# A change to a kernel

A Trainium2 kernel in raw Bass for eight cores. Each change is traced through the code before it is run; then its result is given, and at the end why.

## The inputs

From the reference program:

~~~python
D_MODEL = 1024
BATCH = 8
SEQ = 2048
DEPTH = 4
N_META = 16
EXPAND = 2
D_INNER = EXPAND * D_MODEL
POOL_WINDOWS = (2, 4, 8, 16)
N_POOL_GROUPS = len(POOL_WINDOWS)
POOL_GROUP = D_INNER // N_POOL_GROUPS
GLA_HEADS = 4
GLA_DK_TOTAL = D_INNER // 2
GLA_DK = GLA_DK_TOTAL // GLA_HEADS
GLA_DV = D_INNER // GLA_HEADS
GATE_RANK = 16
GATE_TAU = 16.0
CHUNK = 64
EPS = 1e-6
N_POOL_LAYERS = (DEPTH + 1) // 2
N_GLA_LAYERS = DEPTH // 2
GLA_IN = 2 * GLA_DK_TOTAL + 2 * D_INNER + GATE_RANK
kernel_name = "hybrid_pool_gla_meta_trunk"
def setup_inputs(seed: int = 0) -> dict:
    key = jax.random.key(seed)
    ks = jax.random.split(key, 16)
    f32 = jnp.float32
    nrm = lambda k, shape, s: jax.random.normal(k, shape, f32) * s
    return {
        "x": nrm(ks[0], (BATCH, SEQ, D_MODEL), 1.0),
        "meta": nrm(ks[1], (N_META, D_MODEL), 1.0),
        "final_norm": 1.0 + nrm(ks[2], (D_MODEL,), 0.02),
        "pool_norm": 1.0 + nrm(ks[3], (N_POOL_LAYERS, D_MODEL), 0.02),
        "pool_w_in": nrm(ks[4], (N_POOL_LAYERS, D_MODEL, 2 * D_INNER), D_MODEL ** -0.5),
        "pool_w_grp": nrm(ks[5], (N_POOL_LAYERS, N_POOL_GROUPS, POOL_GROUP, POOL_GROUP), POOL_GROUP ** -0.5),
        "pool_scale": 1.0 + nrm(ks[6], (N_POOL_LAYERS, D_INNER), 0.02),
        "pool_w_out": nrm(ks[7], (N_POOL_LAYERS, D_INNER, D_MODEL), D_INNER ** -0.5),
        "gla_norm": 1.0 + nrm(ks[8], (N_GLA_LAYERS, D_MODEL), 0.02),
        "gla_w_in": nrm(ks[9], (N_GLA_LAYERS, D_MODEL, GLA_IN), D_MODEL ** -0.5),
        "gla_w_gate2": nrm(ks[10], (N_GLA_LAYERS, GATE_RANK, GLA_DK_TOTAL), GATE_RANK ** -0.5),
        "gla_b_gate": nrm(ks[11], (N_GLA_LAYERS, GLA_DK_TOTAL), 0.1),
        "gla_head_norm": 1.0 + nrm(ks[12], (N_GLA_LAYERS, D_INNER), 0.02),
        "gla_w_out": nrm(ks[13], (N_GLA_LAYERS, D_INNER, D_MODEL), D_INNER ** -0.5),
    }
~~~

## The kernel

This version passes the check below. Parts that the changes do not touch are left out, as marked.

~~~python
from contextlib import ExitStack
import heapq
import numpy as np
import concourse.bass as bass
import concourse.mybir as mybir
from concourse.bass_utils import run_bass_kernel_spmd
F32 = mybir.dt.float32
BF16 = mybir.dt.bfloat16
AF = mybir.ActivationFunctionType
ALU = mybir.AluOpType
D = 1024
SEQ = 2048
NMETA = 16
L = SEQ + NMETA
NT = 17
DI = 2048
WINS = (2, 4, 8, 16)
GROUPS = (2, 3, 1, 0)
EPS = 1e-6
ENGS = ("pe", "act", "dve", "pool", "sp")
class Buf:
    __slots__ = ("name", "lw", "rd", "psum", "lo", "hi", "phase", "over")
    def __init__(self, name, psum=False, lo=None, hi=None, phase=None):
        self.name = name
        self.lw = None
        self.rd = []
        self.psum = psum
        self.lo, self.hi, self.phase = lo, hi, phase
        self.over = []
class Op:
    __slots__ = ("i", "eng", "fn", "deps", "dur", "tail", "sem", "bytes", "idx", "semval", "done", "prio", "users", "nd", "vc", "start", "tag", "chan")
class Prog:
    SEM = 120.0
    PE_SLACK = 400.0
    DMA_NS_PER_BYTE = 1.0 / 270.0
    DMA_FIX = 2200.0
    TR_FIX = 5000.0
    ROUNDS = 6
    def __init__(self):
        self.ops = []
        self.dsems = {}
        self.last_pe = None
    def _touch(self, op, reads, writes):
        deps = {}
        def need(o, raw):
            if o is None or o is op:
                return
            deps[o.i] = deps.get(o.i, False) or raw
        for b in reads:
            need(b.lw, True)
# ... lines 51 to 54 left out
            if b.psum:
                for r in b.rd:
                    if r.eng != op.eng:
                        need(r, False)
        for b in writes:
# ... lines 60 to 71 left out
        op.deps = deps
    def _new(self, eng, fn, reads, writes, dur, tail):
        op = Op()
        op.i = len(self.ops)
        op.eng, op.fn, op.dur, op.tail = eng, fn, dur, tail
        op.sem, op.bytes = None, 0
        op.prio = op.i
        self.ops.append(op)
        self._touch(op, reads, writes)
        if eng == "pe":
            self.last_pe = op
        return op
    def op(self, eng, fn, reads, writes, dur, tail=150.0):
        return self._new(eng, fn, reads, writes, dur, tail)
    def dma(self, queue, sem, fn, reads, writes, nbytes, chan="bulk", after=()):
        op = self._new(queue, fn, reads, writes, 1000.0 if queue == "pool" else 60.0, 0.0)
        op.sem, op.bytes, op.chan = sem, nbytes, chan
        for o in after:
            op.deps.setdefault(o.i, True)
        self.dsems.setdefault(sem, 0)
        return op
    def schedule(self):
        best = None
        for it in range(self.ROUNDS):
            self.list_schedule()
            if best is None or self.span < best[0]:
                best = (self.span, [o.prio for o in self.ops])
            self.deadlines()
        for o, p in zip(self.ops, best[1]):
            o.prio = p
        self.list_schedule()
    def deadlines(self):
        ops = self.ops
        late = [self.span] * len(ops)
        for o in reversed(ops):
            t = o.start if o.eng == "pe" else self.span
            for u in o.users if o.eng != "pe" else ():
                lat = 0.0 if o.eng == u.eng and o.sem is None else self.SEM
                fix = 0.0 if o.sem is None else (self.DMA_FIX if o.chan == "bulk" else self.TR_FIX) + o.bytes * self.DMA_NS_PER_BYTE
                t = min(t, late[u.i] - lat - o.tail - fix - (u.dur if u.eng != "pe" else 0.0))
            late[o.i] = t
        for o in ops:
            if o.eng in ("act", "dve", "pool"):
                o.prio = late[o.i] - o.dur
    def list_schedule(self):
        ops = self.ops
        for o in ops:
            o.users = []
            o.nd = len(o.deps)
            o.done = None
        for o in ops:
            for d in o.deps:
                ops[d].users.append(o)
        future = {e: [] for e in ENGS}
        ready = {e: [] for e in ENGS}
        free = {e: 0.0 for e in ENGS}
        order = {e: [] for e in ENGS}
        dma_free = {"bulk": 0.0, "tr": 0.0}
        def release(o):
            t = 0.0
            for d in o.deps:
                do = ops[d]
                lat = self.SEM + (self.PE_SLACK if o.eng == "pe" else 0.0)
                if do.eng == o.eng and do.sem is None:
                    lat = 0.0
                t = max(t, do.done + lat)
            heapq.heappush(future[o.eng], (t, o.prio, o.i))
        for o in ops:
            if o.nd == 0:
                release(o)
        left = len(ops)
        seq = []
        while left:
            best = None
            for e in ENGS:
                t = None
                if ready[e]:
                    t = free[e]
                elif future[e]:
                    t = max(free[e], future[e][0][0])
                if t is not None and (best is None or t < best[0]):
                    best = (t, e)
            t, e = best
            while future[e] and future[e][0][0] <= t:
                _, p, i = heapq.heappop(future[e])
                heapq.heappush(ready[e], (p, i))
            _, i = heapq.heappop(ready[e])
            o = ops[i]
            o.start = t
            free[e] = t + o.dur
            if o.sem is None:
                o.done = t + o.dur + o.tail
            else:
                s = max(t + o.dur, dma_free[o.chan])
                dma_free[o.chan] = s + o.bytes * self.DMA_NS_PER_BYTE
                o.done = dma_free[o.chan] + (self.DMA_FIX if o.chan == "bulk" else self.TR_FIX)
            order[e].append(o)
            seq.append(o)
            left -= 1
            for u in o.users:
                u.nd -= 1
                if u.nd == 0:
                    release(u)
        self.order = order
        self.seq = seq
        self.span = max(o.done for o in ops)
    def place(self):
        ops = self.ops
        cnt = {e: 0 for e in ENGS}
        dcount = {s: 0 for s in self.dsems}
        for e in ENGS:
            for o in self.order[e]:
                if o.sem is None:
                    cnt[e] += 1
# ... lines 186 to 193 left out
        for o in self.seq:
            k = known[o.eng]
            waits = {}
            for d, raw in sorted(o.deps.items(), reverse=True):
                do = ops[d]
                if do.sem is None:
                    if do.eng == o.eng == "pe":
                        continue
                    key, val = do.eng, do.idx
                else:
                    key, val = do.sem, do.semval
# ... lines 205 to 214 left out
            for key, val in waits.items():
                for d in o.deps:
                    do = ops[d]
                    dk = do.eng if do.sem is None else do.sem
                    if dk != key and dk in waits and do.vc.get(key, 0) >= val:
                        drop.append(key)
                        break
# ... lines 222 to 227 left out
            else:
                o.vc[o.sem] = o.semval
            self.q[o.eng].append((waits, o))
    def emit(self, nc, E):
        esem = {e: E(nc.semaphore("s_" + e)) for e in ENGS}
        dsem = {s: E(nc.semaphore("d_" + s)) for s in self.dsems}
        block = E(nc.Block())
        def replay(e, h):
            for waits, o in self.q[e]:
                for k, v in waits.items():
                    h.wait_ge(esem[k] if k in esem else dsem[k], v)
                ins = o.fn(h)
                if ins is None:
                    continue
                if o.sem is not None:
                    ins.then_inc(dsem[o.sem], 16)
                else:
                    ins.then_inc(esem[e], 1)
        @block.tensor
        def _(h):
            replay("pe", h)
        @block.scalar
        def _(h):
            replay("act", h)
        @block.vector
        def _(h):
            replay("dve", h)
        @block.gpsimd
        def _(h):
            replay("pool", h)
        @block.sync
        def _(h):
            replay("sp", h)
def host_consts():
# ... lines 262 to 271 left out
    c[:, 272:336] = inv.reshape(1, 64)
    return c
BLOCKS = [([0, 1], 0, 144)] + [([2 * k, 2 * k + 1], 144 + 256 * (k - 1), 256) for k in range(1, 8)] + [([16], 1936, 128)]
NB = len(BLOCKS)
def tile_col0(i):
    return 0 if i == 0 else NMETA + (i - 1) * 128
def free_n(ap):
    n = 1
    for s in ap.shape[1:]:
        n *= s
    return n
def build(n_layers=4):
    nc = bass.Bass("TRN2", target_bir_lowering=False)
    dt = lambda name, shape: nc.dram_tensor(name, shape, F32, kind="ExternalInput").ap()
# ... lines 286 to 295 left out
    out = nc.dram_tensor("out", [SEQ, D], F32, kind="ExternalOutput").ap()
    Yd = nc.dram_tensor("Yd", [16, 128, 2048], BF16, kind="Internal").ap()
    P = Prog()
    es = ExitStack()
    E = es.enter_context
    sb = lambda name, shape, dtype: E(nc.sbuf_tensor(name, shape, dtype))
# ... lines 302 to 314 left out
    half = sb("half", [128, 16], F32)
    ssb = sb("ssb", [128, NT], F32)
    rstd = sb("rstd", [128, NT], F32)
    rsm = sb("rsm", [128, 16], F32)
    msq = sb("msq", [128, 128], F32)
    msh = sb("msh", [128, 128], BF16)
    msl = sb("msl", [128, 128], BF16)
    psum = E(nc.psum_tensor("ps", [128, 8, 512], F32))
    PS = [psum[:, i, :] for i in range(8)]
    bank = [Buf("bank%d" % i, psum=True) for i in range(8)]
    hb = [[Buf("h0")]] + [[Buf("h%da" % i), Buf("h%db" % i)] for i in range(1, NT)]
    hnTb = [Buf("hnT%d" % i) for i in range(NT)]
    Wb = [Buf("W%d" % k) for k in range(8)]
    b_Ym = [Buf("Ym%d" % u) for u in range(4)]
    b_Yd = [[Buf("Yd%d_%d" % (i, u)) for u in range(4)] for i in range(16)]
    b_vec, b_gT = Buf("vec"), Buf("gT")
    b_stat = [Buf("stat%d" % i) for i in range(NT)]
    b_msq, b_mshl, b_rsm = Buf("msq"), Buf("mshl"), Buf("rsm")
    plan = [
        (0, [("Yra", 4096, BF16, [128, 16, 128])] + [("c%d" % k, 2048, BF16, [128, 8, 128]) for k in range(2)]),
        (8448, [("m0", 2048, F32, [128, 512]), ("m1", 2048, F32, [128, 512])]
         + [("c%d" % k, 2048, BF16, [128, 8, 128]) for k in range(2, 6)]),
        (23552, [("gbc", 4096, F32, [128, D]), ("hnb0", 2048, BF16, [128, D]), ("hnb1", 2048, BF16, [128, D])]),
        (32768, [("Yrc", 4096, BF16, [128, 16, 128])]),
        (40608, [("Yrb", 4096, BF16, [128, 16, 128])]),
        (0, [("SB", 4352, F32, [128, 4, 272]), ("Z0", 2048, BF16, [128, 4, 256]), ("Yt0", 2048, BF16, [128, 2, 4, 128]),
             ("SA", 4352, F32, [128, 4, 272]), ("Z1", 2048, BF16, [128, 4, 256]), ("Yt1", 2048, BF16, [128, 2, 4, 128]),
             ("U1", 4352, F32, [128, 4, 272]), ("ident", 256, BF16, [128, 128])]),
        (32768, [("U0", 4352, F32, [128, 4, 272])]),
        (40608, [("Wg", 4096, BF16, [128, 2048])]),
        (0, [("sz0", 2048, BF16, [128, 4, 256]), ("vb2", 1024, BF16, [128, 512]), ("kd1", 512, BF16, [128, 256]),
             ("kd2", 512, BF16, [128, 256]), ("am1", 256, BF16, [128, 128]), ("vb0", 1024, BF16, [128, 512]),
             ("y1", 1024, BF16, [128, 4, 128]), ("rb1", 512, F32, [128, 128]), ("kd0", 512, BF16, [128, 256]),
             ("gs0", 2048, F32, [128, 2, 256]), ("gs1", 2048, F32, [128, 2, 256]), ("S", 4096, F32, [128, 2, 512]),
             ("qe1", 1024, BF16, [128, 2, 256]), ("ke1", 1024, BF16, [128, 2, 2, 128]), ("Sb", 2048, BF16, [128, 2, 512]),
             ("vb1", 1024, BF16, [128, 512]), ("am0", 256, BF16, [128, 128]), ("y0", 1024, BF16, [128, 4, 128]),
             ("rb0", 512, F32, [128, 128]), ("sz1", 2048, BF16, [128, 4, 256]), ("tf", 2048, F32, [128, 4, 128]),
             ("o2", 1024, BF16, [128, 4, 128])]),
        (32768, [("glrT", 4128, BF16, [128, L]), ("Wglr", 512, BF16, [128, 8, 32]), ("wg2", 1024, BF16, [128, 512]),
                 ("el0", 32, F32, [128, 2, 2]), ("el1", 32, F32, [128, 2, 2]), ("el2", 32, F32, [128, 2, 2]), ("el3", 32, F32, [128, 2, 2]),
                 ("Eq", 2048, F32, [128, 2, 256]), ("Ek", 2048, F32, [128, 2, 256]),
                 ("qe0", 1024, BF16, [128, 2, 256]), ("ke0", 1024, BF16, [128, 2, 2, 128])]),
    ]
    A = {}
    tens = {}
    spots = []
    def spot(name, lo, hi):
        b = Buf(name, lo=lo, hi=hi)
        for c in spots:
            if b.lo < c.hi and c.lo < b.hi:
                b.over.append(c)
                c.over.append(b)
        return b
    top = 0
    for base, items in plan:
        fresh = []
        with ExitStack() as tmp:
            if base:
                tmp.enter_context(nc.sbuf_tensor("at%d" % len(spots), [128, base], mybir.dt.uint8))
            off = base
            for name, nbytes, dtype, shape in items:
                tens[name] = tmp.enter_context(nc.sbuf_tensor(name, shape, dtype))
# ... lines 377 to 392 left out
    T = tens
    def mm(reads, writes, lst, par=1.0):
        dur = 0.0
        for o_, l_, r_, st, sp_ in lst:
            dur += max(28.0, free_n(r_) / 2.4 + 2.5)
        def fn(e):
            ins = None
            for o_, l_, r_, st, sp_ in lst:
                ins = e.matmul(o_, lhsT=l_, rhs=r_, start=st, stop=sp_)
            return ins
        P.op("pe", fn, reads, writes, dur / par, 170.0)
    def tr(reads, writes, lst, idn):
        def fn(e):
            ins = None
            for o_, i_ in lst:
                ins = e.transpose(out=o_, in_=i_, identity=idn)
            return ins
        P.op("pe", fn, reads, writes, 57.0 * len(lst), 170.0)
    def xbar(sem, out_, in_, reads, writes, nbytes):
        P.dma("sp", sem, lambda q: q.dma_start_transpose(out=out_, in_=in_), reads, writes, nbytes, chan="tr")
    def act(reads, writes, out_, in_, func, scale=1.0, bias=0.0, accum=None, psum=False):
        n = free_n(in_)
        dur = n / 1.2 + (52.0 if psum else 94.0)
        for v in (scale, bias):
            if not isinstance(v, float):
                dur += 93.0
        if accum is not None:
            dur += 95.0
        kw = {}
        if accum is not None:
            kw["accum_out"] = accum
        if not (isinstance(bias, float) and bias == 0.0):
            kw["bias"] = bias
        P.op("act", lambda e: e.activation(out=out_, in_=in_, func=func, scale=scale, **kw), reads, writes, dur, 130.0)
    def dve_dur(n):
        return n / 0.96 + 120.0
    def stt(reads, writes, out_, a, s, b, op0, op1):
        P.op("dve", lambda e: e.scalar_tensor_tensor(out=out_, in0=a, scalar=s, in1=b, op0=op0, op1=op1),
             reads, writes, dve_dur(free_n(out_)) + (0.0 if isinstance(s, float) else 60.0), 100.0)
    def tt(eng, reads, writes, out_, a, b, op, fast=False):
        n = free_n(out_)
        P.op(eng, lambda e: e.tensor_tensor(out=out_, in0=a, in1=b, op=op), reads, writes,
             n / 1.92 + 120.0 if fast else dve_dur(n) if eng == "dve" else n * 1.75 + 150.0, 100.0)
    def copy(eng, reads, writes, out_, a):
        n = free_n(out_)
        P.op(eng, lambda e: e.tensor_copy(out=out_, in_=a), reads, writes,
             dve_dur(n) if eng == "dve" else n * 1.0 + 100.0, 100.0)
    def dma(queue, sem, out_, in_, reads, writes, nbytes, **kw):
        return P.dma(queue, sem, lambda q: q.dma_start(out=out_, in_=in_), reads, writes, nbytes, **kw)
    b_tri = Buf("tri")
    b_iw = b_m16 = Buf("iw")
    b_ones, b_eps, b_nb = Buf("ones"), Buf("eps"), Buf("nb")
    P.op("dve", lambda e: e.memset(ones[:], 1.0), [], [b_ones], 100.0)
    P.op("dve", lambda e: e.memset(epsc[:], EPS), [], [b_eps], 100.0)
# ... lines 447 to 450 left out
    free = list(range(8))
    wslot = {}
    wpend = []
    def take(key):
        wslot[key] = free.pop(0)
        return wslot[key]
    def give(*keys):
        for key in keys:
            free.append(wslot.pop(key))
    def wload(key, src, after=()):
        k = take(key)
        return dma("pool", "W%d" % k, Ws[k][:], src, [], [Wb[k]], 1 << 20, after=after)
    b_wuh = [Buf("wu0"), Buf("wu1")]
    def unit_pieces(ui):
        if units[ui][0] % 2 == 0:
            return [("wu", ui), ("wg", ui), ("z", ui)]
        return [("qk", ui), ("v", ui), ("z", ui)]
    def load_piece(key, after=()):
        what, ui = key
        if what == "wg":
            dma("pool", "Wg", tens["Wg"][:], wpack[ui][:, 0:2048], [], [A["Wg"]], 128 * 8192, after=after)
        elif what == "wo":
            li, blk = ui
            wload(("wo", blk), wo[li, blk], after)
        else:
            c0 = {"qk": 0, "v": 4096, "z": 8192 if units[ui][0] % 2 else 4096, "wu": 8192}[what]
            wload(key, wpack[ui][:, c0:c0 + 4096], after)
    def paced(n=1):
        for _ in range(n):
            if wpend and (free or wpend[0][0] == "wg"):
                load_piece(wpend.pop(0), [P.last_pe])
    rot = [0]
    pbanks = [(0, 1, 2, 3)]
    def proj_bank():
        rot[0] += 1
        return pbanks[0][rot[0] % len(pbanks[0])]
    def fold(ui):
        cs = wslot[("c", ui)] if ui == 0 else take(("c", ui))
        wk = wslot[("wu", ui)]
        WuT = Ws[wk][:, :].rearrange("p (fc n) -> p fc n", fc=4)
        wgv = tens["Wg"][:, :].rearrange("p (fc n) -> p fc n", fc=4)
        for mt in range(8):
            b = proj_bank()
            mm([Wb[wk], A["Wg"]] + ([b_wuh[mt // 4]] if ui == 0 else []), [bank[b]],
               [(PS[b][:, :], WuT[:, fc, mt * 128:(mt + 1) * 128], wgv[:, fc, :], fc == 0, fc == 3) for fc in range(4)])
            act([bank[b]], [Wb[cs]], Ws[cs][:, mt * 512:(mt + 1) * 512], PS[b][:, :], AF.Copy, psum=True)
        give(("wu", ui))
    def bc_tok(ap):
        return ap.unsqueeze(2).to_broadcast([128, 8, 16])
    def bc_kc(ap):
        return ap.unsqueeze(1).to_broadcast([128, 8, 16])
# ... lines 502 to 507 left out
        for t_, src in enumerate((msh, msl)):
# ... lines 509 to 513 left out
        m3 = msq[:, :].rearrange("p (k t) -> p k t", k=8)
# ... lines 515 to 517 left out
    def rsqrt(reads, writes, out_, in_):
        n = free_n(out_)
        P.op("dve", lambda e: e.tensor_scalar(out=out_, in0=in_, scalar1=EPS, scalar2=None, op0=ALU.add), reads, writes, 80.0, 100.0)
        P.op("pool", lambda e: e.tensor_tensor(out=out_, in0=out_, in1=half[:, 0:n], op=ALU.pow), writes + [b_eps], writes, 150.0, 100.0)
    def rms(i, k):
        act(hb[i], [b_hnb[k], b_stat[i]], hnb[k][:, :], h[:, i - 1, :], AF.Square, scale=D ** -0.5, accum=ssb[:, i:i + 1])
        rsqrt([b_stat[i]], [b_stat[i]], rstd[:, i:i + 1], ssb[:, i:i + 1])
    def norm_tile_pe(i, b):
        k = nrot[0] % 2
        nrot[0] += 1
        rms(i, k)
        stt(hb[i] + [b_stat[i], b_gbc], [b_hnb[k]], hnb[k][:, :], h[:, i - 1, :], rstd[:, i:i + 1], gbc[:, :], ALU.mult, ALU.mult)
        pT = PS[b][:, :].bitcast(BF16).rearrange("p (kc n) -> p kc n", kc=8)
        tr([b_hnb[k], A["ident"]], [bank[b]], [(pT[:, kc, :], hnb[k][:, kc * 128:(kc + 1) * 128]) for kc in range(8)], tens["ident"][:, :])
        c0 = tile_col0(i)
        act([bank[b]], [hnTb[i]], hnT[:, :, c0:c0 + 128], pT, AF.Copy, psum=True)
    def norm_tile(i):
        k = nrot[0] % 2
        nrot[0] += 1
        rms(i, k)
        stt(hb[i] + [b_stat[i], b_gbc], [b_hnb[k]], hnb[k][:, :], h[:, i - 1, :], rstd[:, i:i + 1], gbc[:, :], ALU.mult, ALU.mult)
        c0 = tile_col0(i)
        xbar("hnt%d" % k, hnT[:, :, c0:c0 + 128], hnb[k][:, :], [b_hnb[k]], [hnTb[i]], 262144)
    def load_gain(li):
        dma("sp", "gbc", gbc[:], gains[li:li + 1, :].partition_broadcast(128), [], [b_gbc], 524288)
    def norm_block(li, bi, b):
        for t_ in BLOCKS[bi][0]:
            if t_ == 0:
                norm_meta(li, b)
            else:
                norm_tile_pe(t_, 4)
    def glr_block(bi, b):
        tiles, c0, n = BLOCKS[bi]
        mm([hnTb[t_] for t_ in tiles] + [b_wglr], [bank[b]],
           [(PS[b][32 * (kc % 4):32 * (kc % 4) + 32, 0:n], Wglr[:, kc, :], hnT[:, kc, c0:c0 + n], kc < 4, kc >= 4) for kc in range(8)], 3.0)
        act([bank[b]], [b_glrT[bi]], glrT[:, c0:c0 + n], PS[b][:, 0:n], AF.Copy, psum=True)
    def final_tile(i):
        k = nrot[0] % 2
        nrot[0] += 1
        rms(i, k)
        stt(hb[i] + [b_stat[i], b_gbc], hb[i], h[:, i - 1, :], h[:, i - 1, :], rstd[:, i:i + 1], gbc[:, :], ALU.mult, ALU.mult)
        dma("sp", "out%d" % (i % 4), out[(i - 1) * 128:i * 128, :], h[:, i - 1, :], hb[i], [], 524288)
    def after_tile(li, t_):
        if li + 1 < n_layers:
            if t_ == 0:
                norm_meta(li + 1, 7)
            else:
                norm_tile(t_)
        elif t_ > 0:
            final_tile(t_)
    def offs_of(bi):
        tiles, c0, n = BLOCKS[bi]
        return [(t_, tile_col0(t_) - c0, NMETA if t_ == 0 else 128) for t_ in tiles]
    def y_store(t_, u, src, rd, sem):
        dma("sp", sem, Yd[t_ - 1][:, u * 512:(u + 1) * 512], src, rd, [b_Yd[t_ - 1][u]], 131072)
    def pool_layer(li, ui0):
        j = li // 2
        pbanks[0] = (0, 1, 2, 3, 5, 6, 7)
        for gi in range(4):
# ... lines 577 to 588 left out
            for bi in range(NB):
                if ui == 0 and bi == 3:
                    dma("pool", "cst2", tri[:], cst[:, 128:272], [], [b_tri], 65536, after=[xs[12]])
                if bi in ((3, 4, 5) if ui == 0 else (0, 1, 2, 3)):
# ... lines 593 to 602 left out
                def zpart():
                    for k in range(2):
                        b = proj_bank()
                        pz = PS[b][:, 0:2 * n].rearrange("p (f m) -> p f m", f=2)
                        mm(rd + [Wb[zs]], [bank[b]],
                           [(pz[:, f, :], Wz[:, kc, (2 * k + f) * 128:(2 * k + f + 1) * 128], hnT[:, kc, c0:c0 + n], kc == 0, kc == 7)
                            for f in range(2) for kc in range(8)])
                        act([bank[b]], [A[Zn]], Z[:, 2 * k:2 * k + 2, 0:n], pz, AF.Silu, psum=True)
# ... lines 611 to 625 left out
                def window():
                    e_ = 16 + n
                    steps = {2: [("SA", "U", 16, 1)], 4: [("SA", "U", 14, 1), ("SB", "SA", 16, 2)],
                             8: [("SA", "U", 10, 1), ("SB", "SA", 12, 2), ("SA", "SB", 16, 4)],
                             16: [("SA", "U", 2, 1), ("SB", "SA", 4, 2), ("SA", "SB", 8, 4), ("SB", "SA", 16, 8)]}[w]
                    fin = None
                    for dst, src, a, d in steps:
                        sn = Un if src == "U" else src
                        tt("dve" if d == 8 else "pool", [A[sn]], [A[dst]], T[dst][:, :, a:e_], T[sn][:, :, a:e_], T[sn][:, :, a - d:e_ - d], ALU.add)
                        fin = dst
                    F = T[fin]
                    if bi == 0:
                        iw = invw[:, u * 16:u * 16 + 16].unsqueeze(1).to_broadcast([128, 4, 16])
                        tt("dve", [A[fin], b_iw], [A[fin]], F[:, :, 16:32], F[:, :, 16:32], iw, ALU.mult)
                    stt([A[fin], A[Un]], [A[fin]], F[:, :, 16:e_], F[:, :, 16:e_], 1.0 / w, U[:, :, 16:e_], ALU.mult, ALU.subtract)
                    if n == 256:
                        tt("dve", [A[fin], A[Zn]], [A[Yn]], Yt[:, :, :, :].rearrange("p t f m -> p f t m"),
                           F[:, :, 16:e_].rearrange("p f (t m) -> p f t m", t=2), Z[:, :, 0:n].rearrange("p f (t m) -> p f t m", t=2), ALU.mult)
                    else:
                        for k, (t_, o, m) in enumerate(offs_of(bi)):
                            dst, db = (Ym[:, 4 * u:4 * u + 4, :], b_Ym[u]) if t_ == 0 else (Yt[:, k, :, :], A[Yn])
                            tt("dve", [A[fin], A[Zn]], [db], dst, F[:, :, 16 + o:16 + o + m], Z[:, :, o:o + m], ALU.mult)
                    for k, (t_, o, m) in enumerate(offs_of(bi)):
                        if t_ > 0:
# ... lines 650 to 657 left out
                else:
                    zpart()
                    upart()
                if gi == 3 and bi == NB - 1:
                    give(("c", ui), ("z", ui))
                if gi == 3 and bi == 8:
                    wo_sums((6, 2))
                window()
                if bi == 6 and gi < 3:
                    fold(ui + 1)
                if gi == 3 and bi == 4:
                    wo_sums((4, 5))
                if gi == 3 and bi == 5:
                    meta_out(li)
                    wo_sums((1,))
            if gi < 3:
                give(("c", ui), ("z", ui))
        for _ in out_phase(li):
            pass
    def meta_out(li):
        R = [wslot[("wo", k)] for k in range(4)]
        Bv = [Ws[k][:, :].rearrange("p (kc n) -> p kc n", kc=8) for k in R]
        if li + 1 < n_layers:
            pm = PS[7][:, 0:128].rearrange("p (k t) -> p k t", k=8)
            mm(b_Ym + [Wb[k] for k in R], [bank[7]],
               [(pm[:, dc, :], Bv[2 * (kc // 8) + dc // 4][:, kc % 8, (dc % 4) * 128:(dc % 4 + 1) * 128], Ym[:, kc, :], kc == 0, kc == 15)
                for dc in range(8) for kc in range(16)])
            tt("dve", [bank[7]] + hb[0], hb[0], hmf, hmf, PS[7][:, 0:128], ALU.add)
    def wo_sums(keys):
        for key, x, y, op in ((4, 0, 3, ALU.add), (5, 0, 1, ALU.add), (1, 1, 3, ALU.subtract), (6, 2, 3, ALU.add), (2, 2, 0, ALU.subtract)):
            if key in keys:
                k = take(("wo", key)) if key > 3 else wslot[("wo", key)]
                x, y = wslot[("wo", x)], wslot[("wo", y)]
                for c in range(0, 4096, 2048):
                    tt("dve", [Wb[x], Wb[y]], [Wb[k]], Ws[k][:, c:c + 2048], Ws[x][:, c:c + 2048], Ws[y][:, c:c + 2048], op, fast=True)
    def out_phase(li):
        last = li == n_layers - 1
        sl = {k: wslot[("wo", k)] for k in range(7)}
        Bv = {k: Ws[x][:, :].rearrange("p (kc n) -> p kc n", kc=8) for k, x in sl.items()}
        B11, B12m, B21m, B22, Bd, Bt, Bb = range(7)
        nb = "Yrb" if li % 2 == 0 else "Yrc"
        Ya, Yb = T["Yra"], T[nb]
        crot = [0]
        wpend.extend(unit_pieces(4 * li + 4) if not last else [])
        def pieces():
            while wpend and (free or wpend[0][0] == "wg"):
                load_piece(wpend.pop(0), [P.last_pe] if p == 1 else [])
        def comb(x, y, op):
            cn = "c%d" % (crot[0] % 6)
            crot[0] += 1
            rd = {id(b): b for b in (x[1], y[1])}
            tt("dve", list(rd.values()), [A[cn]], T[cn][:, :, :], x[0], y[0], op, fast=True)
            return T[cn], A[cn]
        for p in range(8):
            ta, tb = 2 * p + 1, 2 * p + 2
            for t_, yn in ((ta, "Yra"), (tb, nb)):
                dma("sp", yn, T[yn][:, :, :].rearrange("p k m -> p (k m)"), Yd[t_ - 1], b_Yd[t_ - 1], [A[yn]], 524288)
            A11, A12 = (Ya[:, 0:8, :], A["Yra"]), (Ya[:, 8:16, :], A["Yra"])
            A21, A22 = (Yb[:, 0:8, :], A[nb]), (Yb[:, 8:16, :], A[nb])
            hp = h[:, ta - 1:tb, :].rearrange("p t (c n) -> p (t c) n", c=2)
            hq = [hb[ta][0], hb[ta][1], hb[tb][0], hb[tb][1]]
            def prod(b, x, w):
                mm([x[1], Wb[sl[w]]], [bank[b]],
                   [(PS[b], x[0][:, kc, :], Bv[w][:, kc, :], kc == 0, kc == 7) for kc in range(8)])
            def pick(ap, i, j):
                return ap[:, i:j + 1:j - i, :]
            def addh(i, j, b, c=None):
                bufs = hq[i:j + 1]
                src = PS[b].unsqueeze(1).to_broadcast([128, 2, 512]) if c is None else psum[:, b:c + 1, :]
                tt("dve", [bank[b]] + ([] if c is None else [bank[c]]) + bufs, bufs, pick(hp, i, j), pick(hp, i, j), src, ALU.add)
            def side(b, k, plus, minus):
                mn = "m%d" % k
                act([bank[b]], [A[mn]], T[mn][:, :], PS[b], AF.Copy, psum=True)
                for q, op in ((plus, ALU.add), (minus, ALU.subtract)):
                    tt("pool", [A[mn], hq[q]], [hq[q]], hp[:, q, :], hp[:, q, :], T[mn][:, :], op)
            def m3():
                prod(2, A11, B12m)
                addh(1, 3, 2)
            def m4():
                prod(0, A22, B21m)
                addh(0, 2, 0)
            def m1(x):
                prod(1, x, Bd)
                addh(0, 3, 1)
            def m5(x):
                prod(5, x, B22)
                side(5, 0, 1, 0)
            def m2(x):
                prod(6, x, B11)
                side(6, 1, 2, 3)
            if p == 1:
                pieces()
            if p == 0:
                m5(comb(A11, A12, ALU.add))
                m2(comb(A21, A22, ALU.add))
                yield
                load_gain(min(li + 1, 4))
                if not last:
                    after_tile(li, 0)
                    if li % 2 == 0:
                        gla_consts((li + 1) // 2)
                m1(comb(A11, A22, ALU.add))
                m3()
                s6 = comb(A21, A11, ALU.subtract)
                s7 = comb(A12, A22, ALU.subtract)
                m4()
            else:
                s1 = comb(A11, A22, ALU.add)
                s5 = comb(A11, A12, ALU.add)
                m3()
                m4()
                s2 = comb(A21, A22, ALU.add)
                s6 = comb(A21, A11, ALU.subtract)
                s7 = comb(A12, A22, ALU.subtract)
                if p == 7:
                    give(("wo", B12m), ("wo", B21m))
                    pieces()
                m1(s1)
                m5(s5)
                m2(s2)
            prod(3, s7, Bb)
            prod(4, s6, Bt)
            addh(0, 3, 3, 4)
            if p == 7:
                give(*[("wo", k) for k in (Bd, B22, B11, Bt, Bb)])
            if li % 2 == 0 and p >= 2:
                glr_block(p - 2, 7)
            after_tile(li, ta)
            after_tile(li, tb)
        if last:
            return
        if li % 2 == 0:
            nxt = gla_layer(li + 1, 4 * li + 4)
            nxt.gates(0)
            nxt.start()
            nxt.run()
        else:
            fold(4 * li + 4)
    def gla_consts(j):
        dma("pool", "wglr", Wglr[:, :, :], wglrp[j].rearrange("p (kc n) -> p kc n", kc=8), [], [b_wglr], 128 * 8 * 32 * 4, after=[P.last_pe])
        for hd in range(2):
            load_wg2(j, hd)
    def load_wg2(j, hd):
        k = hd % 2
        dma("pool", "wg2%d" % k, wg2[:, k * 256:(k + 1) * 256], wg2p[j][:, hd * 256:(hd + 1) * 256], [], [b_wg2[k]], 128 * 1024, after=[P.last_pe])
    class GlaLayer:
        pass
    def gla_layer(li, ui0):
        j = li // 2
        last = li == n_layers - 1
        steps = [(hd, bi) for hd in range(4) for bi in range(NB)]
        S, Sb, o2 = T["S"], T["Sb"], T["o2"]
        Eq, Ek = T["Eq"], T["Ek"]
        prev_el = [None]
        def gates(k_):
            hd, bi = steps[k_]
            tiles, c0, n = BLOCKS[bi]
            el, b_el = T["el%d" % (k_ % 4)], A["el%d" % (k_ % 4)]
            offs = offs_of(bi)
            pg = PS[3][:, 0:2 * n].rearrange("p (f m) -> p f m", f=2)
            mm([b_glrT[bi], b_wg2[hd % 2]], [bank[3]],
               [(pg[:, dc, :], wg2[:, (hd % 2) * 256 + dc * 128:(hd % 2) * 256 + (dc + 1) * 128], glrT[:, c0:c0 + n], True, True)
                for dc in range(2)])
            for dc in range(2):
                act([bank[3], b_nb], [A["Eq"]], Eq[:, dc, 0:n], pg[:, dc, :], AF.Exp, scale=-1.0,
                    bias=nbias[:, j * 8 + hd * 2 + dc:j * 8 + hd * 2 + dc + 1], psum=True)
            act([A["Eq"]], [A["Eq"]], Eq[:, :, 0:n], Eq[:, :, 0:n], AF.Ln, bias=1.0)
            for dc in range(2):
                for t_, o, m in offs:
                    P.op("dve", lambda e, dc=dc, o=o, m=m: e.tensor_tensor_scan(
                        out=Eq[:, dc, o:o + m], data0=ones[:, 0:m], data1=Eq[:, dc, o:o + m], initial=0.0, op0=ALU.mult, op1=ALU.add),
                        [A["Eq"], b_ones], [A["Eq"]], m * 2 / 0.96 + 68.0, 100.0)
            act([A["Eq"]], [A["Ek"]], Ek[:, :, 0:n], Eq[:, :, 0:n], AF.Exp, scale=1.0 / 16)
            act([A["Eq"]], [A["Eq"]], Eq[:, :, 0:n], Eq[:, :, 0:n], AF.Exp, scale=-1.0 / 16)
            for k, (t_, o, m) in enumerate(offs):
                copy("pool", [A["Eq"]], [b_el], el[:, :, k:k + 1], Eq[:, :, o + m - 1:o + m])
        def proj_qk(k_):
            hd, bi = steps[k_]
            ws = wslot[("qk", ui0 + hd)]
            Wq = Ws[ws][:, 0:2048].rearrange("p (kc n) -> p kc n", kc=8)
            Wk = Ws[ws][:, 2048:4096].rearrange("p (kc n) -> p kc n", kc=8)
            tiles, c0, n = BLOCKS[bi]
            par = k_ % 2
            rd = [hnTb[t_] for t_ in tiles]
            qe, ke = T["qe%d" % par], T["ke%d" % par]
            b_qe, b_ke = A["qe%d" % par], A["ke%d" % par]
            for dst, bd, Wm in ((ke, b_ke, Wk), (qe, b_qe, Wq)):
# ... lines 845 to 851 left out
                else:
# ... lines 853 to 855 left out
                    else:
                        for k, (t_, o, m) in enumerate(offs_of(bi)):
# ... lines 858 to 861 left out
                            else:
                                tt("dve", [bank[b], A["Ek"]], [bd], ke[:, k, :, :], pq[:, :, o:o + 128], Ek[:, :, o:o + 128], ALU.mult)
        def turn_k(k_, k):
            offs = offs_of(steps[k_][1])
            if k < len(offs) and offs[k][0] < NT - 1:
                kn = "kd%d" % (offs[k][0] % 3)
                xbar(kn, T[kn][:, :].rearrange("p (f m) -> p f m", f=2), T["ke%d" % (k_ % 2)][:, k, :, :].rearrange("p f m -> p (f m)"),
                     [A["ke%d" % (k_ % 2)]], [A[kn]], 65536)
        def proj_vz(k_):
            hd, bi = steps[k_]
            vs, zs = wslot[("v", ui0 + hd)], wslot[("z", ui0 + hd)]
            Wv = Ws[vs][:, :].rearrange("p (kc n) -> p kc n", kc=8)
            Wz = Ws[zs][:, :].rearrange("p (kc n) -> p kc n", kc=8)
            tiles, c0, n = BLOCKS[bi]
            rd = [hnTb[t_] for t_ in tiles]
            sz, b_sz = T["sz%d" % (k_ % 2)], A["sz%d" % (k_ % 2)]
            for t_, o, m in offs_of(bi):
                b = proj_bank()
# ... lines 880 to 890 left out
            for k in range(2):
# ... lines 892 to 900 left out
                for f in range(2):
                    stt([bank[b], gsb, b_vec], [b_sz], sz[:, 2 * k + f, 0:n], pz[:, f, :], hnorm(j, hd * 4 + 2 * k + f), gs[:, f, 0:n],
                        ALU.mult, ALU.mult)
        def chunk(k_, k, t_, o, m):
            hd, bi = steps[k_]
            par = k_ % 2
            qe, ke, sz = T["qe%d" % par], T["ke%d" % par], T["sz%d" % par]
            b_qe, b_ke, b_sz = A["qe%d" % par], A["ke%d" % par], A["sz%d" % par]
            el, b_el = T["el%d" % (k_ % 4)], A["el%d" % (k_ % 4)]
            vn = "vb%d" % (t_ % 3)
            vb = T[vn]
            cp = t_ % 2
            kdn, amn, yn, rn = "kd%d" % (t_ % 3), "am%d" % cp, "y%d" % cp, "rb%d" % cp
            kd, am, y, rb, tf = T[kdn], T[amn], T[yn], T[rn], T["tf"]
            live = not (last and t_ == 0)
            if live:
                mm([b_ke, b_qe], [bank[4]],
                   [(PS[4][:, 0:m], ke[:, k, dc, :], qe[:, dc, o:o + m], dc == 0, dc == 1) for dc in range(2)])
                tt("dve", [bank[4], b_tri], [A[amn]], am[:, 0:m], PS[4][:, 0:m],
                   tri[:, 128:144] if t_ == 0 else tri[:, 0:128], ALU.mult)
                po = PS[5][:, 0:4 * m].rearrange("p (f m) -> p f m", f=4)
                lst = []
                for ec in range(4):
                    lst.append((po[:, ec, :], vb[:, ec * 128:(ec + 1) * 128], am[:, 0:m], True, t_ == 0))
                    if t_ > 0:
                        for dc in range(2):
                            lst.append((po[:, ec, :], Sb[:, dc, ec * 128:(ec + 1) * 128], qe[:, dc, o:o + m], False, dc == 1))
                mm([A[vn], A[amn], b_qe] + ([A["Sb"]] if t_ > 0 else []), [bank[5]], lst)
                act([bank[5]], [A["o2"]], o2[:, :, 0:m], po, AF.Square, psum=True)
                tt("pool", [A["o2"]], [A["o2"]], o2[:, 0:2, 0:m], o2[:, 0:2, 0:m], o2[:, 2:4, 0:m], ALU.add)
                tt("pool", [A["o2"]], [A["o2"]], o2[:, 0, 0:m], o2[:, 0, 0:m], o2[:, 1, 0:m], ALU.add)
                tt("dve", [bank[5], b_sz], [A["tf"]], tf[:, :, 0:m], po, sz[:, :, o:o + m], ALU.mult)
            if t_ < NT - 1:
                for dc in range(2):
                    b = 6 + dc
                    mm([A[kdn], A[vn]], [bank[b]], [(PS[b][:, :], kd[:, dc * 128:(dc + 1) * 128], vb[:, :], True, True)])
                    if t_ == 0:
                        copy("dve", [bank[b]], [A["S"]], S[:, dc, :], PS[b][:, :])
                    else:
                        pe_, pk_, pb_ = prev_el[0]
                        stt([bank[b], A["S"], pb_], [A["S"]], S[:, dc, :], S[:, dc, :], pe_[:, dc, pk_:pk_ + 1], PS[b][:, :],
                            ALU.mult, ALU.add)
                act([A["S"], b_el], [A["Sb"]], Sb[:, 0, :], S[:, 0, :], AF.Copy, scale=el[:, 0, k:k + 1])
                P.op("pool", lambda e: e.tensor_scalar(out=Sb[:, 1, :], in0=S[:, 1, :], scalar1=el[:, 1, k:k + 1], scalar2=None, op0=ALU.mult),
                     [A["S"], b_el], [A["Sb"]], 650.0, 100.0)
                prev_el[0] = (el, k, b_el)
            def finish():
                mm([A["o2"], b_ones], [bank[3]], [(PS[3][:, 0:m], ones[:], o2[:, 0, 0:m], True, True)])
                act([bank[3], b_eps], [A[rn]], rb[:, 0:m], PS[3][:, 0:m], AF.Ln, scale=1.0 / 512, bias=epsc[:, 0:1], psum=True)
                act([A[rn]], [A[rn]], rb[:, 0:m], rb[:, 0:m], AF.Exp, scale=-0.5)
                rbc = rb[:, 0:m].unsqueeze(1).to_broadcast([128, 4, m])
                if t_ == 0:
                    tt("dve", [A["tf"], A[rn]], [b_Ym[hd]], Ym[:, 4 * hd:4 * hd + 4, :], tf[:, :, 0:m], rbc, ALU.mult)
                else:
                    tt("pool", [A["tf"], A[rn]], [A[yn]], y[:, :, :], tf[:, :, :], rbc, ALU.mult)
                    y_store(t_, hd, y[:, :, :].rearrange("p f m -> p (f m)"), [A[yn]], "yw%d" % cp)
            if live:
                finish()
        def start():
            proj_qk(0)
            turn_k(0, 0)
            turn_k(0, 1)
            gates(1)
        def run():
            pbanks[0] = (0, 1, 2)
            for k_, (hd, bi) in enumerate(steps):
                ui = ui0 + hd
                if bi == 0:
                    if hd < 3:
                        wpend.extend(unit_pieces(ui + 1))
                    else:
                        wpend.extend([("wo", (li, k)) for k in range(4)])
                if bi < 4:
                    paced()
                proj_vz(k_)
                if k_ < 3:
                    glr_block(NB - 3 + k_, 4)
                if hd == 3 and bi == 5:
                    meta_out(li)
                    wo_sums((4,))
                if bi == NB - 1:
                    give(("v", ui), ("z", ui))
                    if hd == 3:
                        wo_sums((6, 2))
                        ph = out_phase(li)
                        next(ph)
                if k_ + 1 < len(steps):
                    proj_qk(k_ + 1)
                    turn_k(k_ + 1, 0)
                if bi == NB - 2:
                    give(("qk", ui))
                    if hd == 3:
                        wo_sums((5, 1))
                if k_ + 2 < len(steps):
                    gates(k_ + 2)
                for k, (t_, o, m) in enumerate(offs_of(bi)):
                    chunk(k_, k, t_, o, m)
                    if k == 0 and k_ + 1 < len(steps):
                        turn_k(k_ + 1, 1)
                if bi == NB - 1 and hd < 2:
                    load_wg2(j, hd + 2)
            for _ in ph:
                pass
        g = GlaLayer()
        g.gates, g.start, g.run = gates, start, run
        return g
    xv = x.rearrange("p (t d) -> p t d", t=16)
    def xload(i, after=()):
        return dma("sp", "x%d" % i, h[:, i - 1, :], xv[:, i - 1, :], [], hb[i], 524288, after=after)
    xs = [xload(1)]
    load_gain(0)
    dma("sp", "gT", gT[:], gainT[:, :], [], [b_gT], 20480)
    dma("sp", "meta", hmf, metaT[:, :], [], hb[0], 65536)
    dma("pool", "cst", tens["ident"][:], cst[:, 0:128], [], [A["ident"]], 65536)
    load_piece(("wg", 0))
    wuk = take(("wu", 0))
    src = wpack[0][:, 8192:12288].rearrange("p (fc n) -> p fc n", fc=4)
    dst = Ws[wuk][:, :].rearrange("p (fc n) -> p fc n", fc=4)
    wu = [dma("pool", "Wu%d" % k, dst[:, :, k * 512:(k + 1) * 512], src[:, :, k * 512:(k + 1) * 512], [], [b_wuh[k]], 1 << 20) for k in range(2)]
    dma("sp", "vec", vec[:], vecp[:, :], [], [b_vec], 40960, after=[xs[0]])
    dma("sp", "cst3", invw[:], cst[:, 272:344], [], [b_iw], 32768, after=[xs[0]])
    xs += [xload(i, [xs[0]]) for i in (2, 3)]
    load_piece(("z", 0), [wu[0]])
    xs += [xload(i, [wu[1]]) for i in (4, 5)]
    for i in range(6, NT):
        xs.append(xload(i, [xs[i - 3]]))
    P.op("dve", lambda e: e.tensor_scalar(out=nbias[:], in0=vec[:, 64:80], scalar1=-1.0, scalar2=None, op0=ALU.mult),
         [b_vec], [b_nb], 100.0)
    for li in range(0, n_layers, 2):
        pool_layer(li, 4 * li)
    P.schedule()
    P.place()
    fin = {}
    for o in P.ops:
        if o.sem is not None and o.sem.startswith("out"):
            fin[o.sem] = max(fin.get(o.sem, 0), o.semval)
    tail = Op()
    tail.sem, tail.fn = None, (lambda e: None)
    P.q["sp"].append((fin, tail))
    P.emit(nc, E)
    es.close()
    build.prog = P
    return nc
_NC_CACHE = {}
def prep_inputs(x, meta, final_norm, pool_norm, pool_w_in, pool_w_grp, pool_scale, pool_w_out,
# ... lines 1046 to 1052 left out
    for li in range(4):
# ... lines 1054 to 1058 left out
        for u in range(4):
            W = wp[4 * li + u]
# ... lines 1061 to 1089 left out
    xr = [np.ascontiguousarray(xs[b].reshape(16, 128, D).transpose(1, 0, 2).reshape(128, 16 * D)) for b in range(xs.shape[0])]
    return shared, xr
def kernel(x, meta, final_norm, pool_norm, pool_w_in, pool_w_grp, pool_scale, pool_w_out,
           gla_norm, gla_w_in, gla_w_gate2, gla_b_gate, gla_head_norm, gla_w_out, _n_layers=4, _cores=8):
    shared, xr = prep_inputs(x, meta, final_norm, pool_norm, pool_w_in, pool_w_grp, pool_scale, pool_w_out,
                             gla_norm, gla_w_in, gla_w_gate2, gla_b_gate, gla_head_norm, gla_w_out)
    if _n_layers not in _NC_CACHE:
        _NC_CACHE[_n_layers] = build(_n_layers)
    nc = _NC_CACHE[_n_layers]
    in_maps = [dict(shared, x=xr[b]) for b in range(_cores)]
    res = run_bass_kernel_spmd(nc, in_maps, core_ids=list(range(_cores)))
    return np.stack([res.results[b]["out"] for b in range(_cores)], axis=0)
~~~

## The check

Each version is built for the chip and then run in the instruction-level simulator with its race detector on. The run must end, and the outputs must be finite and agree with the reference within bounds. A version can fail by a data race, a semaphore race, a deadlock, NaN or inf, wrong values, a read of memory that it has not written, or a refusal by the build. The simulator fills memory that was never written with NaN and refuses most reads of bytes that still belong to an earlier tile.

## Change 1, to the kernel above

~~~diff
--- before.py
+++ after.py
@@ -94,17 +94,22 @@
         best = None
         for it in range(self.ROUNDS):
             self.list_schedule()
+            print(it, self.span)
             if best is None or self.span < best[0]:
                 best = (self.span, [o.prio for o in self.ops])
-            self.deadlines()
+            self.deadlines(it % 2 == 0)
         for o, p in zip(self.ops, best[1]):
             o.prio = p
         self.list_schedule()
-    def deadlines(self):
+    def deadlines(self, dense):
         ops = self.ops
+        due, t = {}, 0.0
+        for o in self.order["pe"]:
+            due[o.i] = t if dense else o.start
+            t += o.dur
         late = [self.span] * len(ops)
         for o in reversed(ops):
-            t = o.start if o.eng == "pe" else self.span
+            t = due[o.i] if o.eng == "pe" else self.span
             for u in o.users if o.eng != "pe" else ():
                 lat = 0.0 if o.eng == u.eng and o.sem is None else self.SEM
                 fix = 0.0 if o.sem is None else (self.DMA_FIX if o.chan == "bulk" else self.TR_FIX) + o.bytes * self.DMA_NS_PER_BYTE
@@ -336,6 +341,7 @@
          + [("c%d" % k, 2048, BF16, [128, 8, 128]) for k in range(2, 6)]),
         (23552, [("gbc", 4096, F32, [128, D]), ("hnb0", 2048, BF16, [128, D]), ("hnb1", 2048, BF16, [128, D])]),
         (32768, [("Yrc", 4096, BF16, [128, 16, 128])]),
+        (38560, [("Yrd", 4096, BF16, [128, 16, 128])]),
         (40608, [("Yrb", 4096, BF16, [128, 16, 128])]),
         (0, [("SB", 4352, F32, [128, 4, 272]), ("Z0", 2048, BF16, [128, 4, 256]), ("Yt0", 2048, BF16, [128, 2, 4, 128]),
              ("SA", 4352, F32, [128, 4, 272]), ("Z1", 2048, BF16, [128, 4, 256]), ("Yt1", 2048, BF16, [128, 2, 4, 128]),
@@ -695,12 +701,12 @@
         sl = {k: wslot[("wo", k)] for k in range(7)}
         Bv = {k: Ws[x][:, :].rearrange("p (kc n) -> p kc n", kc=8) for k, x in sl.items()}
         B11, B12m, B21m, B22, Bd, Bt, Bb = range(7)
-        nb = "Yrb" if li % 2 == 0 else "Yrc"
-        Ya, Yb = T["Yra"], T[nb]
+        na, nb = ("Yra", "Yrb") if li % 2 == 0 else ("Yrd", "Yrc")
+        Ya, Yb = T[na], T[nb]
         crot = [0]
         wpend.extend(unit_pieces(4 * li + 4) if not last else [])
         def pieces():
-            while wpend and (free or wpend[0][0] == "wg"):
+            while wpend and (p == 7 if wpend[0][0] == "wg" else free):
                 load_piece(wpend.pop(0), [P.last_pe] if p == 1 else [])
         def comb(x, y, op):
             cn = "c%d" % (crot[0] % 6)
@@ -710,9 +716,9 @@
             return T[cn], A[cn]
         for p in range(8):
             ta, tb = 2 * p + 1, 2 * p + 2
-            for t_, yn in ((ta, "Yra"), (tb, nb)):
+            for t_, yn in ((ta, na), (tb, nb)):
                 dma("sp", yn, T[yn][:, :, :].rearrange("p k m -> p (k m)"), Yd[t_ - 1], b_Yd[t_ - 1], [A[yn]], 524288)
-            A11, A12 = (Ya[:, 0:8, :], A["Yra"]), (Ya[:, 8:16, :], A["Yra"])
+            A11, A12 = (Ya[:, 0:8, :], A[na]), (Ya[:, 8:16, :], A[na])
             A21, A22 = (Yb[:, 0:8, :], A[nb]), (Yb[:, 8:16, :], A[nb])
             hp = h[:, ta - 1:tb, :].rearrange("p t (c n) -> p (t c) n", c=2)
             hq = [hb[ta][0], hb[ta][1], hb[tb][0], hb[tb][1]]
@@ -758,9 +764,12 @@
                         gla_consts((li + 1) // 2)
                 m1(comb(A11, A22, ALU.add))
                 m3()
+                yield
                 s6 = comb(A21, A11, ALU.subtract)
+                prod(4, s6, Bt)
                 s7 = comb(A12, A22, ALU.subtract)
                 m4()
+                prod(3, s7, Bb)
             else:
                 s1 = comb(A11, A22, ALU.add)
                 s5 = comb(A11, A12, ALU.add)
@@ -775,8 +784,8 @@
                 m1(s1)
                 m5(s5)
                 m2(s2)
-            prod(3, s7, Bb)
-            prod(4, s6, Bt)
+                prod(3, s7, Bb)
+                prod(4, s6, Bt)
             addh(0, 3, 3, 4)
             if p == 7:
                 give(*[("wo", k) for k in (Bd, B22, B11, Bt, Bb)])
@@ -954,6 +963,8 @@
                 else:
                     tt("pool", [A["tf"], A[rn]], [A[yn]], y[:, :, :], tf[:, :, :], rbc, ALU.mult)
                     y_store(t_, hd, y[:, :, :].rearrange("p f m -> p (f m)"), [A[yn]], "yw%d" % cp)
+            if live and t_ == NT - 1 and hd == 3:
+                return finish
             if live:
                 finish()
         def start():
@@ -994,11 +1005,13 @@
                 if k_ + 2 < len(steps):
                     gates(k_ + 2)
                 for k, (t_, o, m) in enumerate(offs_of(bi)):
-                    chunk(k_, k, t_, o, m)
+                    fin = chunk(k_, k, t_, o, m)
                     if k == 0 and k_ + 1 < len(steps):
                         turn_k(k_ + 1, 1)
                 if bi == NB - 1 and hd < 2:
                     load_wg2(j, hd + 2)
+            next(ph)
+            fin()
             for _ in ph:
                 pass
         g = GlaLayer()
~~~

### Trace

1. Hunks in order.
 - `schedule` and `deadlines(dense)`: priorities only, plus a print. `due` holds summed PE durations on even rounds and `o.start` on odd rounds.
 - `plan`: new spot `Yrd`, 4096 bytes at 38560.
 - `out_phase`: `na, nb` become `("Yrd", "Yrc")` on odd layers. This also adds a DMA semaphore named `Yrd`.
 - `pieces()`: `wg` is loaded only at p == 7.
 - DMA loop and `A11, A12`: renamed to `na`.
 - p == 0: a second `yield` after `m3()`; `prod(4, s6, Bt)` and `prod(3, s7, Bb)` move up (banks 4 and 3).
 - The else branch keeps its own two products.
 - `chunk`: returns `finish` for t_ = 16, hd = 3.
 - `run`: `fin = chunk(...)`, then `next(ph)`, `fin()`, and the rest of `ph`. This touches tf, o2, rb0, y0 and bank 3.

2. Scheduler. Does a changed priority drop an order? `release` runs only when `u.nd == 0`, so list order always respects `deps`, and `place` derives waits from those deps. `self.order["pe"]` exists because `list_schedule` runs before `deadlines`, and it holds every PE op, so `due[o.i]` is defined. Only `act`, `dve` and `pool` priorities change. SP and Pool DMA issue is still dependency-driven. The print has no effect on the chip.

3. Placement of `Yrd`. The group at 32768 adds up as glrT to 36896, Wglr to 37408, wg2 to 38432, el0..el3 to 38560, Eq to 40608, Ek to 42656, qe0 to 43680, ke0 to 44704. `Yrd` spans 38560..42656, which is Eq plus Ek. It ends below 44704, so this group does not grow. The start is a multiple of 32 (1205 x 32). `Yrc` spans 32768..36864, so the two Y tiles are disjoint.
 Are Eq and Ek still wanted when `Yrd` is first filled? That fill is at k_ = 35. `gates(35)` was recorded at k_ = 33 and `proj_qk(35)` at k_ = 34, both earlier. No later user of Eq or Ek exists in that layer, so placement is sound.

4. `Yrd` against `Wg` (40608..44704). On li = 1 the pending pieces are wu, wg, z of unit 8. Seven `wo` slots are held, so one of eight is free. At p = 1, wu takes it and wg stops the loop because p is not 7. At p = 7, m3, m4, s1, s5, s2, s6 and s7 have all been recorded before `pieces()`. The remaining products read c tiles. Two slots were freed just before, so wg loads and z takes one. On even layers the pieces are qk, v, z, with no wg. `fold(8)` then finds wu and Wg loaded and a free slot. `p` is bound before any call, so this closes.

5. The `Yrd` semaphore. Each trip reads the tile through combs and `prod`, and the next trip writes the same `A["Yrd"]`. Trip p+1's DMA therefore follows readers that waited for trip p's full increment. The Trainium skill's DMA page asks for one semaphore per in-flight slot, and this use has one slot.

6. The moved products. At p = 0, `prod(4, s6, Bt)` writes bank 4 and `prod(3, s7, Bb)` bank 3, with `addh(0, 3, 3, 4)` after both. In `run`, `fin()` comes between `m3()` and those products. It writes bank 3 and reads it with the Ln activation before `prod(3, ...)` starts a new group, so there is no open group to damage. The p = 0 combs use c0..c4, within the rotation of six. `s7` is recorded after s6, and each c tile is written before its product. The banks close.

7. Generator trips. For GLA, the first `next(ph)` reaches the first yield, `next(ph)` after the loops reaches the new one, and the `for` finishes. In a pool layer the `for` passes both. The last chunk call is hd = 3, t_ = 16, where `live` is true, so `fin` is callable. Yd[15] is read only at p = 7, after `finish` stores it.

8. Which bytes does the deferred `finish` read, and what was recorded in between? The GLA group at 0 adds up as sz0 2048, vb2 3072, kd1 3584, kd2 4096, am1 4352, vb0 5376, y1 6400, rb1 6912, kd0 7424, gs0 9472, gs1 11520, S 15616, qe1 16640, ke1 17664, Sb 19712, vb1 20736, am0 20992, y0 22016, rb0 22528, sz1 24576, tf 26624, o2 27648. So tf is 24576..26624 and o2 is 26624..27648.
 The third plan group starts at 23552 with gbc, 4096 bytes: 23552..27648. It covers the tail of sz1, all of tf and all of o2.

9. Order of recording on li = 1. `chunk(35, 0, 16, ...)` writes o2 (Square, then two Pool adds) and tf (`tt("dve", [bank[5], b_sz], [A["tf"]], ...)`). It then returns `finish` unrun. `next(ph)` resumes at `load_gain(min(li + 1, 4))`, which records `dma("sp", "gbc", gbc[:], gains[...]..., [], [b_gbc], 524288)`. Only after that does `fin()` record `mm([A["o2"], b_ones], [bank[3]], ...)` and `tt("pool", [A["tf"], A[rn]], [A[yn]], ...)`. In the old order `finish` ran inside `chunk`, so the gain DMA came after both reads. Now the DMA cannot gain a write-after-read edge to readers that do not exist yet.

10. What orders the late reads against the gain DMA? The printed read rule is `for b in reads: need(b.lw, True)`. For o2 that names the Pool add, and for tf the DVE multiply. Neither is the gain DMA, whose last-writer entry belongs to gbc. Lines 51 to 54 of `_touch` are left out and might add an edge through `over`; that is not guessed at. On the printed rule, the DMA into 23552..27648 and the PE read of 26624.. plus the Pool read of 24576.. are unordered in both directions. Queue `sp` is not `pe` or `pool`, so no engine order helps. Waits for bank 3 or rb0 do not name semaphore `gbc` either.

11. If an edge did exist, the reads would follow the load and see gains. o2[:, 0, :] would be fp32 gains of columns 768..831 taken as bf16 halves. The low halves carry arbitrary signs, and Ln of a negative sum gives NaN. That way fails too, so no schedule saves the version. Layer 3 repeats the fault with `gains[4]`.

12. Other writes before `fin()`: the m1 comb is c2 at 12544..14592, over S, which t_ = 16 no longer needs. `norm_meta(li + 1, 7)` is partly left out and uses bank 7. Neither touches tf or o2 on the printed lines.

13. Weighing: the `Yrd`, `Wg` and bank changes hold. The certain fault is `load_gain` recorded ahead of the postponed `finish`, over tf and o2. The forecast is that the race detector reports the gain DMA against the reads of o2 or tf. NaN from the Ln is the alternative if the unseen lines order them.

Verdict before the run: it fails with a data race (chance of passing: 4 in 100).

### Result

The version read memory that it had not written, or went out of bounds.

~~~text
RuntimeError: Attempt to read data for sbuf tensor o2 (id: 85) accessed memory that's potentially conflicting with
  - gbc (line 382, 
~~~

## Trying a fix

Steps 8 to 10 found it: `o2` (26624..27648) lies in `gbc` (23552..27648), and `load_gain` is recorded before the postponed `fin()` reads `o2`. The message, cut after "line 382", names that pair. The gain load must be recorded after `fin()`. Moving it past the new `yield` keeps the postponement; it also covers `tf` and layer 3.

~~~diff
--- before.py
+++ after.py
@@ -758,5 +758,4 @@
                 m2(comb(A21, A22, ALU.add))
                 yield
-                load_gain(min(li + 1, 4))
                 if not last:
                     after_tile(li, 0)
@@ -766,4 +765,5 @@
                 m3()
                 yield
+                load_gain(min(li + 1, 4))
                 s6 = comb(A21, A11, ALU.subtract)
                 prod(4, s6, Bt)
~~~

The gain DMA is now recorded after the PE read of `o2` and the Pool read of `tf`, so its write waits for both. Between the yields, `c2` covers 12544..14592 and the products use banks 1 and 2, clear of `finish`. Token norms still follow the load. `norm_meta` now precedes it; that likely needs only `gT`, but its lines are left out. No count or size changes. A fault hidden behind the first is the remaining risk. Chance of passing: 88 in 100.

The patched version passed the check.

The run bears out the order of `load_gain` after `fin()`, and that `norm_meta` gives right values without the new gain (not run on a chip). The patch cures the fault and keeps the postponed `finish`. "The gain load must be recorded after `fin()`" is too strong: separate bytes would also do. That "its write waits for both" rests on left-out lines of `_touch`, a guess.

## Why change 1 failed

The deciding rule is the check's: most reads of bytes that another tile holds are refused. The layout and the recording order come from the code. In the original kernel `finish()` ran inside `chunk`, before the generator resumed, and that protected these reads.

By the code, a chip would be harmed when the load lands first: the ones matmul would read gains as squares, and `tf` would be replaced too.

The trace in hindsight. Steps 8 and 9 reached the cause, and their byte sums recount correctly. The class went wrong in steps 10, 11 and 13. Step 10 called the accesses "unordered in both directions" on the printed read rule alone, although `b.over` exists and the deciding lines of `_touch` are left out. Step 11 then took the ordered case to NaN: "the reads would follow the load and see gains".

The check says that the simulator refuses most reads of bytes that still belong to an earlier tile. Such a read stops at the ones matmul on `o2`, before the Ln. The run ended at this refusal.

In the unordered case, a read before the load would still get the right bytes and only the missing order would be at fault. The patched version passed with the scheduler hunks, `Yrd` and the moved products in place.

To carry over. When a closure that still reads overlaid tiles is postponed past a generator's resume, list every write recorded in that resume and compare byte ranges with the closure's reads. If an overlaying write is recorded first, weigh the checker's refusal of another tile's bytes before a race or NaN.
